# A change to a kernel

A Trainium2 kernel in raw Bass. Each change is traced through the code before it is run; then its result is given, and at the end why.

## The inputs

From the reference program:

~~~python
D_MODEL = 1024
BATCH = 1
SEQ = 512
DEPTH = 2
GRID_W = 64
CTX_LEN = 256
N_Q_HEADS = 8
N_KV_HEADS = 2
HEAD_DIM = 64
ATTN_WIDTH = N_Q_HEADS * HEAD_DIM
KV_WIDTH = N_KV_HEADS * HEAD_DIM
Q_BLOCK = 128
ROPE_THETA = 10000.0
POOL_WINDOWS = (2, 4, 8, 16)
N_POOL_GROUPS = 4
POOL_GROUP_DIM = 128
POOL_WIDTH = N_POOL_GROUPS * POOL_GROUP_DIM
MIX_IN_WIDTH = ATTN_WIDTH + 2 * KV_WIDTH + POOL_WIDTH
MIX_OUT_WIDTH = ATTN_WIDTH + POOL_WIDTH
CONV_WIDTH = D_MODEL
CONV_K = 3
N_EXPERTS = 16
EXPERT_FF = 1024
CAPACITY_FACTOR = 2
NORM_EPS = 1e-6
DEEPNORM_ALPHA = (2 * DEPTH) ** 0.25
DEEPNORM_BETA = (8 * DEPTH) ** -0.25
LRU_WIDTH = D_MODEL // 2
LRU_BLOCKS = 8
LRU_BLOCK = LRU_WIDTH // LRU_BLOCKS
CONV_WIDTH_2 = 4
LRU_C = 8.0
RET_HEADS = 8
RET_DIM = 64
RET_WIDTH = RET_HEADS * RET_DIM
RET_CHUNK = 128
RET_THETA = 10000.0
AB_IN = 2 * LRU_WIDTH + 4 * RET_WIDTH
AB_OUT = LRU_WIDTH + RET_WIDTH
NSA_HEADS = 16
NSA_KV_GROUPS = 4
NSA_HEAD_DIM = 64
CMP_LEN = 32
SLC_LEN = 64
def setup_inputs(seed=0):
    out = dict(first_inputs(seed))
    for name, value in second_inputs(seed + 1).items():
        if name != "x":
            out[name + "_2"] = value
    return out
def setup_inputs(seed=0):
    import zlib
    import numpy as np
    out = dict(_drawn_inputs(seed))
    spreads = {}
    factors = {'ctx': 8.0,
     'c_ctx': 3.017,
     'b_mod': 5.708,
     'q_norm_g': 8.0,
     'k_norm_g': 8.0,
     'pool_scale': 8.0,
     'attn_norm_2': 5.291,
     'gate_a_b_2': 8.0,
     'gate_x_b_2': 8.0,
     'cmp_pe_k_2': 64.0,
     'cmp_pe_v_2': 64.0,
     'ffn_norm_2': 5.931,
     'final_norm_2': 32.632}
    for name, (base, spread) in spreads.items():
        noise = np.random.default_rng([zlib.crc32(name.encode()), seed]).standard_normal(out[name].shape)
        drawn = base * np.exp(spread * noise) if base else spread * noise
        out[name] = __import__('jax').numpy.asarray(drawn.astype(out[name].dtype))
    for name, factor in factors.items():
        out[name] = (out[name] * factor).astype(out[name].dtype)
    return out
~~~

## The kernel

This version passes the check below. Parts that the changes do not touch are left out, as marked.

~~~python
from contextlib import ExitStack
from itertools import islice
import numpy as np
import concourse.bass as bass
from concourse import mybir
F32 = mybir.dt.float32
F32R = mybir.dt.float32r
ALU = mybir.AluOpType
ACT = mybir.ActivationFunctionType
AX = mybir.AxisListType.X
P = 128
D = 1024
S = 512
NT = S // P
NC = D // P
CTX = 256
DH = 64
E = 16
# ... lines 19 to 21 left out
EPS = 1e-6
ALPHA = 4.0 ** 0.25
NEG = -1e30
N_CMP = (S - 32) // 16 + 1
HALF = 512
# ... lines 27 to 36 left out
    bn_stats = bn_aggr = dma_start = then_inc = wait_ge = skip
# ... lines 38 to 42 left out
        self.eng, self.n, self.seen = eng, 0, {}
    def wait_ge(self, sem, value):
        if value > self.seen.get(sem.name, 0):
            self.seen[sem.name] = value
            self.eng.wait_ge(sem, value)
    def last(self):
        return self.sem, self.n
    def mark(self, *names):
        self.n += 1
        for name in names:
            self.k.note(name, self.sem, self.n)
        return self.sem, 1
    def end(self, stage):
        self.k.note(("end", stage, self.name), self.sem, self.n)
# ... lines 57 to 59 left out
        self.place = {}
        self.begin()
    def begin(self):
        self.holder, self.turn = [None] * 8, {}
    def take(self, T, job, ring=(0, 8), n=1):
        lo, hi = ring
        at = -(-self.turn.get(ring, 0) // n) * n
        self.turn[ring] = at + n
        i = lo + at % (hi - lo)
        for b in range(i, i + n):
            if self.holder[b] is not None:
                freed = self.k.every("free", *self.holder[b])
                assert freed or self.k.counting, self.holder[b]
                for sem, value in freed:
                    T.wait_ge(sem, value)
            self.holder[b] = job
        self.place[job] = (i, n)
        return self.of(job)
    def of(self, job):
        i, n = self.place[job]
        return self.ap[:, i, :] if n == 1 else self.ap[:, i:i + n, :]
class Arena:
    def __init__(self, nc, offset, words):
        self.nc, self.offset, self.words, self.at, self.made = nc, offset, words, 0, 0
    def place(self, at, shape, dtype=F32):
        n = int(np.prod(shape))
        self.made += 1
        v = self.nc.alloc_sbuf_tensor_at(f"scratch{self.made}", [P, n], dtype, offset=self.offset + 4 * at)[:, :]
        if len(shape) == 2:
            v = v.rearrange("p (a b) -> p a b", a=shape[0])
        elif len(shape) == 3:
            v = v.rearrange("p (a b c) -> p a b c", a=shape[0], b=shape[1])
        return v
# ... lines 93 to 109 left out
        self.holder = {}
# ... lines 111 to 139 left out
        self.holder[i] = key
# ... lines 141 to 158 left out
        for key, src, _ in self.plan:
# ... lines 160 to 163 left out
        key, src, take = self.plan[i]
# ... lines 165 to 168 left out
    def hi(self, A, i):
        view, hi, lo = self.views(i)
        A.wait_ge(*self.k.at("landed", self.plan[i][0]))
        A.wait_ge(*self.k.at("unit used", self.n0 + i - 2))
        act(A, hi, view, ACT.Copy, ("unit hi", self.n0 + i))
    def lo(self, V, i):
        view, hi, lo = self.views(i)
        key = self.plan[i][0]
# ... lines 177 to 183 left out
def tt(V, out, a, b, op, *names):
    V.wait_ge(*V.last())
    V.eng.tensor_tensor(out, a, b, op).then_inc(*V.mark(*names))
# ... lines 187 to 192 left out
def stt(V, out, a, s, b, op0, op1, *names):
    V.wait_ge(*V.last())
    V.eng.scalar_tensor_tensor(out, a, s, b, op0, op1).then_inc(*V.mark(*names))
# ... lines 196 to 198 left out
def recip(V, out, in_, *names):
    V.wait_ge(*V.last())
    V.eng.reciprocal(out, in_).then_inc(*V.mark(*names))
def fill(V, out, value, *names):
    V.wait_ge(*V.last())
    V.eng.memset(out, value).then_inc(*V.mark(*names))
def copy(V, out, in_, *names):
    V.wait_ge(*V.last())
    V.eng.tensor_copy(out, in_).then_inc(*V.mark(*names))
def act(A, out, in_, fn, *names, **kw):
    A.wait_ge(*A.last())
    A.eng.activation(out, in_, fn, **kw).then_inc(*A.mark(*names))
# ... lines 211 to 215 left out
def mm(T, out, lhsT, rhs, start, stop, *names):
    ins = T.eng.matmul(out, lhsT, rhs, start=start, stop=stop)
    if names:
        ins.then_inc(*T.mark(*names))
# ... lines 220 to 272 left out
        self.T, self.V, self.A, self.G, self.Y = (
            Lane(self, n, self.sem(f"{n}_done")) for n in ("pe", "dve", "act", "pool", "sync"))
        self.psum = Psum(self, ctx.enter_context(nc.psum_tensor("psum", [P, 8, HALF], F32))[:, :, :])
# ... lines 276 to 279 left out
        self.ident = self.consts[:, 0:P]
# ... lines 281 to 286 left out
        place = self.arena.place
# ... lines 288 to 305 left out
    def at(self, *name):
        got = self.table.get(name)
        if got is None:
            assert self.counting or name[0] == "unit used" and name[1] < 0, name
            return self.T.sem, 0
        assert len(got) == 1, name
        return got[0]
# ... lines 313 to 318 left out
        if key not in self.load_sems:
# ... lines 320 to 323 left out
        self.note(("loaded", key), sem, 16 * len(pairs))
# ... lines 325 to 338 left out
def chunk_units(name, w, c0, c1, n0, n1):
    plan = []
    for p0 in range(c0, c1, 8):
        p1 = min(p0 + 8, c1)
# ... lines 343 to 350 left out
def feature_bank(k, T, units, i, j, x, job, last, ring=(0, 8), chunk=None):
    hi, lo = units.ready(T, i)
    s = slice(j * P, (j + 1) * P)
    bank = k.psum.take(T, job, ring)
# ... lines 355 to 361 left out
def feature_pe(k, T, units, x, job, chunk=None):
    at = 0
# ... lines 364 to 368 left out
def token_pe(k, T, units, tiles, job, width, total, ring=(0, 8), between=None):
    banks = []
    c0 = 0
    for i in range(len(units)):
        hi, lo = units.ready(T, i)
# ... lines 374 to 400 left out
    def act(self, A):
        k, m = self.k, self.mods[0]
        A.wait_ge(*k.at("cond zero"))
        A.wait_ge(*k.at("loaded", "cond"))
        for i in range(2):
            act(A, m["cond"][:, :, i], m["raw"][:, i, :], ACT.Silu, ("cond", i))
class Modulation(Nothing):
# ... lines 408 to 411 left out
        self.key = ("mod", layer)
        self.steps = self.HALVES
    def pool(self, G):
        d, cols = self.k.dram, self.m["bias_cols"]
# ... lines 416 to 421 left out
    def products(self, T, j, ring=None):
# ... lines 423 to 426 left out
        bank = k.psum.take(T, (*self.key, j), ring or self.ring)
# ... lines 428 to 434 left out
    def sums(self, T, i, ring=None):
# ... lines 436 to 438 left out
        bank = k.psum.take(T, (*self.key, "sum", i), ring or self.ring)
# ... lines 440 to 443 left out
    def part_out(self, lane, j, before=None):
# ... lines 445 to 453 left out
    def sum_out(self, V, i):
        k = self.k
        V.wait_ge(*k.at("full", *self.key, "sum", i))
        bank = k.psum.of((*self.key, "sum", i)).rearrange("p (n g r) -> p n r g", n=4, g=4)
        cols = self.m["cols"][:, 4 * i:4 * i + 4, :]
# ... lines 459 to 527 left out
def spread_pe(k, T, key, diag, ring=(0, 7)):
    for half in range(2):
        T.wait_ge(*k.at("diag", key))
        T.wait_ge(*k.at("ones"))
        bank = k.psum.take(T, (key, "spread", half), ring)
# ... lines 533 to 535 left out
class PostNorm(Nothing):
    alone, reader = False, None
    POOLED = NT - 2
    def __init__(self, k, key, gate_cols, gain_name, bias_name, layer):
        self.k, self.key, self.gate_cols, self.layer = k, key, gate_cols, layer
        self.names = gain_name, bias_name
        self.row, self.diag = k.arena(D), k.arena(NC, P)
# ... lines 543 to 557 left out
    def combine(self, V, t, half):
        k = self.k
        job = (self.key, "out", t, half)
        zb = self.z_of(t, half)
        V.wait_ge(*k.at("full", *job))
        tt(V, zb, k.psum.of(job), self.row[:, half * HALF:(half + 1) * HALF], ALU.mult, ("free", *job))
        stt(V, zb, k.h[:, t, half * HALF:(half + 1) * HALF], ALPHA, zb, ALU.mult, ALU.add, (self.key, "sum", t, half))
        return zb
    def z_of(self, t, half=None):
        z = self.z[:, t % self.z.shape[1], :]
        return z if half is None else z[:, half * HALF:(half + 1) * HALF]
    def stats(self, V, t):
        k = self.k
        b = t % self.mv.shape[1]
        if t >= self.z.shape[1]:
            V.wait_ge(*k.at("full", self.reader, "turn", t - self.z.shape[1], 1))
            V.wait_ge(*k.at(self.key, "norm", t - self.z.shape[1]))
        for half in range(2):
            x = self.combine(V, t, half)
            V.wait_ge(*V.last())
            V.eng.bn_stats(self.st[:, t % 2, half, :], x).then_inc(*V.mark())
        V.wait_ge(*V.last())
        V.eng.bn_aggr(self.mv[:, b, :], self.st[:, t % 2, :, :]).then_inc(*V.mark())
        inverse_root_a(V, self.r[:, b, :], self.mv[:, b, 1:2], 1.0, (self.key, "var", t))
    def finish(self, V, t):
        b = t % self.mv.shape[1]
        V.wait_ge(*self.k.at(self.key, "root", t))
        recip(V, self.r[:, b, :], self.r[:, b, :])
        stt(V, self.mv[:, b, 1:2], self.mv[:, b, 0:1], -1.0, self.r[:, b, :], ALU.mult, ALU.mult, (self.key, "shift", t))
    def gained(self, V, t):
        k = self.k
        V.wait_ge(*k.at(self.key, "norm", t))
        if t == 0:
            V.wait_ge(*k.at("loaded", f"{self.key}_gain"))
        tt(V, k.h[:, t, :], self.normed(t), self.gain, ALU.mult, (self.key, "gained", t))
        if t >= self.POOLED or self.alone:
            tt(V, k.h[:, t, :], k.h[:, t, :], self.bias, ALU.add, (self.key, "h", t))
    def normed(self, t):
        self.k.V.wait_ge(*self.k.at(self.reader, "h split", t))
        return self.k.h[:, t, :]
    def root_act(self, A, t):
        r = self.r[:, t % self.mv.shape[1], :]
        A.wait_ge(*self.k.at(self.key, "var", t))
        act(A, r, r, ACT.Sqrt, (self.key, "root", t))
    def norm_act(self, A, t):
        b = t % self.mv.shape[1]
        self.root_act(A, t)
        A.wait_ge(*self.k.at(self.key, "shift", t))
        self.normal(A, t, self.r[:, b, :], self.mv[:, b, 1:2])
# ... lines 607 to 611 left out
    def norm_pool(self, G, t):
        k = self.k
        if t < self.POOLED:
            G.wait_ge(*k.at(self.key, "gained", t))
# ... lines 616 to 646 stand in the diff
            names = [("free", *job)] + ([(self.key, "norm", t)] if half else [])
            act(A, self.z_of(t, half), self.k.psum.of(job), ACT.Identity, *names, scale=scale, bias=bias)
class InPlaceNorm(PostNorm):
    POOLED = 0
    def z_of(self, t, half=None):
        z = self.k.h[:, t, :]
        return z if half is None else z[:, half * HALF:(half + 1) * HALF]
    def combine(self, V, t, half):
        k = self.k
        job = (self.key, "out", t, half)
        zb = self.z_of(t, half)
        part = self.z[:, t % 2, half * HALF:(half + 1) * HALF]
        V.wait_ge(*k.at("full", *job))
        tt(V, part, k.psum.of(job), self.row[:, half * HALF:(half + 1) * HALF], ALU.mult, ("free", *job))
        stt(V, zb, zb, ALPHA, part, ALU.mult, ALU.add, (self.key, "sum", t, half))
        return zb
    def half_stats(self, V, t, half):
        x = self.combine(V, t, half)
        V.wait_ge(*V.last())
        V.eng.bn_stats(self.st[:, t, half, :], x).then_inc(*V.mark())
    def moments(self, V, t):
        V.wait_ge(*V.last())
        V.eng.bn_aggr(self.mv[:, t, :], self.st[:, t, :, :]).then_inc(*V.mark())
        inverse_root_a(V, self.r[:, t, :], self.mv[:, t, 1:2], 1.0, (self.key, "var", t))
    def normal(self, A, t, scale, bias):
        for q in range(2):
            A.wait_ge(*self.k.at("full", self.reader, "turn", t, q))
        super().normal(A, t, scale, bias)
def project_out_sync(k, Y, key, w):
    for half in range(2):
        k.ring.load(Y, (key, half), rows(w, 0, NC, half * HALF, (half + 1) * HALF))
def project_out_tile(k, T, key, xT, t, ring=(0, 7), halves=(0, 1)):
    for half in halves:
        T.wait_ge(*k.at("landed", (key, half)))
        w = k.ring.pieces[(key, half)]
        job = (key, "out", t, half)
        bank = k.psum.take(T, job, ring)
# ... lines 684 to 688 left out
class MixerOut(Nothing):
    def __init__(self, k, key, before, m, w, xT, gain, bias, layer, heads=False, rest=None):
        self.k, self.key, self.before, self.w, self.xT, self.heads = k, key, before, w, xT, heads
        self.norm = PostNorm(k, key, m["cols"][:, 16:24, 0], gain, bias, layer)
        self.next = None
        self.rest = rest
    def sync(self, Y):
# ... lines 696 to 699 left out
        own = self.w[0:HALF].rearrange("(i g d) n -> i d g n", i=2, g=4)
        for half in range(2):
# ... lines 702 to 731 left out
    def act(self, A):
        self.k.fence(A, self.before)
        self.norm.spread(A, 0)
        for t in range(NT - 1):
            self.norm.norm_act(A, t)
            self.next.split_act(A, t)
            for q in range(2):
                self.next.turned_out(A, t, q)
            self.next.part_out(A, t)
        for q in range(2):
            self.next.turned_out(A, NT - 1, q)
        self.norm.root_act(A, NT - 1)
        A.end(self.key)
        self.next.exp_act(A)
        self.norm.normal_act(A, NT - 1)
        self.next.split_act(A, NT - 1)
# ... lines 748 to 779 left out
class SplitMixerOut(MixerOut):
    def __init__(self, k, key, conv, m, w, gain, bias, layer, base):
        at = k.arena.at
        super().__init__(k, key, conv.KEY, m, w, conv.yT, gain, bias, layer)
        k.arena.at = at
        self.norm = InPlaceNorm(k, key, m["cols"][:, 16:24, 0], gain, bias, layer)
        place, units = k.arena.place, conv.units
        self.spare = units.n0 + len(units) - 2
        self.x = [place(k.unit_region + self.spare % 2 * SLOT, (NC, S), F32R), place(base, (NC, S), F32R)]
        self.high = [place(base + 3 * NC * S, (NC, HALF), F32R), place(base + NC * S + 2 * D, (NC, HALF), F32R)]
# ... lines 790 to 793 left out
        k, (key, c) = self.k, self.chunks(i)
# ... lines 795 to 797 left out
        k, (key, c) = self.k, self.chunks(i)
# ... lines 799 to 809 left out
    def tile(self, T, t, half, between=None):
        k, job = self.k, (self.key, "out", t, half)
        low = k.ring.low_pieces[(self.key, half)]
        bank = k.psum.take(T, job, (0, 7))
# ... lines 814 to 822 left out
    def turn(self, T, t):
# ... lines 824 to 895 left out
def rotate(V, x0, x1, out0, out1, cos, sin, tmp, shape, read=(), done=()):
    n, heads, half = shape
# ... lines 898 to 915 left out
class AttnInputs(Nothing):
    KEY = "attn in"
    KV, FILL, TURN, Q = (0, 3), (2, 4), (0, 2), (4, 8)
    NK = (CTX + S) // P
    PAD = 16
    def __init__(self, k, m, first, cat):
        self.k, self.m, self.first = k, m, first
# ... lines 923 to 927 left out
        self.kn, self.st = k.arena(self.NK, P), k.arena(48)
# ... lines 929 to 931 left out
        self.square = k.arena.place(cat + 4 * S, (2 * HALF,))
        self.half = k.arena.place(cat + 6 * S, (2, HALF))
        first.parts = self.inv
# ... lines 935 to 998 left out
        banks = [k.psum.take(T, ("q", "in", h), self.Q, 2) for h in range(2)]
# ... lines 1000 to 1033 left out
        for half in range(2):
# ... lines 1035 to 1072 left out
        at = 0 if what == "k" else 16 + 16 * what[1]
        return self.st[:, at:at + n]
    def root(self, A, what, n):
        s = self.stat(what, n)
        A.wait_ge(*self.k.at("mean square", what))
        act(A, s, s, ACT.Sqrt, ("root", what))
    def dve(self, V):
        k, m, f = self.k, self.m, self.first
        cols = m["cols"]
        for i in range(2):
            self.kv_units.lo(V, i)
        for half in range(2):
# ... lines 1085 to 1097 left out
        st = self.stat("k", 12)
# ... lines 1099 to 1102 left out
        st = st.rearrange("p (t h) -> p t h", h=2).unsqueeze(3).to_broadcast([P, self.NK, 2, DH])
# ... lines 1104 to 1144 left out
class Attention(Nothing):
# ... lines 1146 to 1152 left out
        k.arena.at = inputs.heads_end
# ... lines 1154 to 1163 left out
    def pool(self, G):
# ... lines 1165 to 1170 left out
        for g in range(4):
# ... lines 1172 to 1178 left out
            means, own = x.dbl[:, (g + 1) % 2, 0:S], x.pad[:, g, PAD:PAD + S]
# ... lines 1180 to 1189 left out
        last = len(self.steps)
# ... lines 1191 to 1209 left out
        for i, bank, at, n0, n1 in ((0, 0, 0, 0, 512), (1, 1, 256, 0, 256), (1, 2, 0, 256, self.N), (0, 1, 0, 512, self.N)):
# ... lines 1211 to 1229 left out
    def turned(self, lane, n, i, k0):
        k = self.k
        g, t = self.steps[n]
        job = ("pt", n, i, k0)
        lane.wait_ge(*k.at("full", *job))
        if n >= 2:
            lane.wait_ge(*k.at("turned used", n - 2))
        PT = self.PT[n % 2]
        if k0 == 0:
            evac(lane, PT[:, i, 0:4, :], k.psum.of(job).rearrange("p (a b) -> p a b", a=4), ("free", *job))
        else:
            evac(lane, PT[:, :, 4:6, :], k.psum.of(job).rearrange("p (h a b) -> p h a b", h=2, a=2), ("free", *job))
# ... lines 1242 to 1244 left out
        for job in ((n, 0, 0), (n, 0, 4), (n, 1, 0)):
# ... lines 1246 to 1248 left out
        bank = k.psum.of(("values", g))
# ... lines 1250 to 1258 left out
    def act(self, A):
# ... lines 1260 to 1262 left out
        last = len(self.steps)
        for n in range(last + 3):
            if 2 <= n < last + 2:
                self.turned(A, n - 2, 0, 0)
            if n < last:
# ... lines 1268 to 1271 left out
                for i in range(2):
                    act(A, self.prob[:, b, i, :], self.score_view(n)[:, i, :], ACT.Exp,
                        *([("exp", n), ("free", "scores", n)] if i else []),
                        bias=self.neg[:, b, i:i + 1], scale=1.0, accum_out=self.sum[:, b, i:i + 1])
# ... lines 1276 to 1279 left out
            if (g := self.pool_step(n - 1)) is not None:
                A.wait_ge(*k.at("full", "p out", g))
                act(A, self.m["catT"][:, 4 + g, :], k.psum.of(("p out", g)), ACT.Copy, ("free", "p out", g),
                    scale=self.p_scale[:, g:g + 1])
# ... lines 1284 to 1290 left out
        last = len(self.steps)
# ... lines 1292 to 1303 left out
    def normalise(self, V, n):
        b = n % self.BUFS
        sm, pr = self.sum[:, b, :], self.prob[:, b]
# ... lines 1307 to 1313 left out
        job = (key, "turn", c)
        bank = k.psum.take(T, job)
        for t in range(NT):
            tr(T, k, bank[:, t * P:(t + 1) * P], src[:, t, c * P:(c + 1) * P], *([("full", *job)] if t == NT - 1 else []))
class ShortConv(Nothing):
    KEY = "conv"
    def __init__(self, k, m, experts):
        self.k, self.m, self.experts, self.before = k, m, experts, experts.end_key
# ... lines 1322 to 1324 left out
        k.arena.at = experts.work_at
# ... lines 1326 to 1329 left out
        self.norm = experts.norm
        self.gain, self.bias, self.scale, self.shift = (k.arena.place(experts.cols_at + 8 * i, (NC,)) for i in range(4))
        w = k.dram["w_conv_in"]
        plans = [column_units(("conv_in", part), w, part * D, (part + 1) * D) for part in (1, 2, 0)]
        self.units = Units(k, [u for three in zip(*plans) for u in three])
        k.arena.at = top
# ... lines 1336 to 1341 left out
    def pe(self, T):
        k = self.k
        banks = []
        for t in range(NT):
            T.wait_ge(*k.at(self.before, "norm", t))
            for c in range(2 * t + 2):
                first = t if c < 2 * t else 0
# ... lines 1349 to 1390 left out
    def scales(self, V):
        k, cols = self.k, self.m["cols"]
# ... lines 1393 to 1407 left out
    def dve(self, V):
# ... lines 1409 to 1419 left out
        V.wait_ge(*k.at("loaded", "conv_taps"))
# ... lines 1421 to 1440 left out
    def taken(self, V, i):
# ... lines 1442 to 1447 left out
        stt(V, y, z[:, b, 1:S + 1], self.taps[:, 1, i:i + 1], y, ALU.mult, ALU.add)
        stt(V, y, z[:, b, 2:S + 2], self.taps[:, 2, i:i + 1], y, ALU.mult, ALU.add)
    def gate(self, V, i):
        k, y = self.k, self.yT[:, i, :]
# ... lines 1452 to 1459 stand in the diff
    def __init__(self, k, layer, m, before, rest=None):
        self.k, self.layer, self.before, self.rest = k, layer, before, rest
        self.key = ("experts", layer)
        self.end_key = f"scatter{layer}"
        cols = m["cols"]
        self.shift, self.scale, self.gate_cols = cols[:, 24:32, 0], cols[:, 32:40, 0], cols[:, 40:48, 0]
        place, at = k.arena.place, k.arena.at
        self.xeT = place(at, (E // 2, NC, P))
        self.high = place(at, (E // 2, NC, P), F32R)
        if not k.ring.lent:
            k.ring.lent = [(place(at + 2 * NC * P + i * SLOT, [SLOT]), k.sem(f"lent_slot{i}_landed")) for i in range(LENT_SLOTS)]
        self.diag = place(at, (NC, P))
        low = at + NC * E * CAP
        small = low + 2 * D + 64
        self.aff, self.rank, self.slot_gate, self.mx, self.best = (
# ... lines 1475 to 1480 stand in the diff
        self.h_parts = [place(parts + i * NT * D, (NT, D), F32R) for i in range(2)]
        self.slotsT = place(parts, (8, S), F32R)
        onehot = parts + 2 * NT * D
        w = onehot + D
# ... lines 1485 to 1506 left out
    def low_of(self, pair):
        return self.low[min(pair // 2, 2)][:, pair % 2 if pair < 4 else pair - 4, :]
    def order(self):
        jobs = [(t, half) for t in range(NT) for half in range(2)]
        for e in range(E):
# ... lines 1512 to 1517 left out
            if e == 2:
                yield "gates", (0, 1)
            if e in (3, 5):
                yield "rows", (e + 1) // 2
                yield "gates", (0, (e + 1) // 2)
# ... lines 1523 to 1528 stand in the diff
                yield "flip", e
            if e in (7, 8):
                yield from (("slots", t) for t in (2 * e - 14, 2 * e - 13))
            if e == 8:
                yield from (("gates", (1, pr)) for pr in range(4))
# ... lines 1534 to 1544 stand in the diff
        job = (key, "turn", t, q)
        bank = k.psum.take(T, job, (0, 7))
        for i in range(4):
            tr(T, k, bank[:, i * P:(i + 1) * P], self.source.z_of(t)[:, long_chunk(4 * q + i)], *([("full", *job)] if i == 3 else []))
    def router_dve(self, V):
        k = self.k
        gain, bias = self.norm_cols
        V.wait_ge(*k.at("loaded", f"router{self.layer}"))
# ... lines 1553 to 1561 left out
        V.eng.tensor_tensor_scan(self.triangle, k.ones, k.ident, 0.0, ALU.mult, ALU.add).then_inc(*V.mark((self.key, "triangle")))
# ... lines 1563 to 1568 left out
    def rows_w_dve(self, V):
        k, key = self.k, self.key
        V.wait_ge(*k.at("full", key, "rows"))
# ... lines 1572 to 1574 left out
    def logits_pe(self, T, t):
        k, key = self.k, self.key
        T.wait_ge(*k.at(key, "router"))
        for q in range(2):
            T.wait_ge(*k.at("free", key, "turn", t, q))
# ... lines 1580 to 1640 left out
    def sync(self, Y):
# ... lines 1642 to 1659 left out
        Y.wait_ge(*k.at(self.end_key, "back", 1, NT - 1, 1))
        self.norm.pool_loads(Y)
        k.ring.narrow()
    def pe(self, T):
        k, key = self.k, self.key
        T.wait_ge(*k.at(key, "aff"))
# ... lines 1666 to 1681 left out
        for t in range(1, NT):
            mm(T, bank[:, t * E:NT * E], k.ones, chosen[:, 0:(NT - t) * E], False, t == NT - 1,
               *([("full", key, "rank")] if t == NT - 1 else []))
        self.rows_pe(T, 0)
# ... lines 1686 to 1695 stand in the diff
        for c in range(NC):
            act(A, self.diag[:, c, :], k.ident, ACT.Copy, *([("diag", self.end_key)] if c == NC - 1 else []),
                scale=self.gate_cols[:, c:c + 1])
        if self.rest:
            self.rest.rest_act(A)
        for half in range(2):
            A.wait_ge(*k.at("full", self.end_key, "spread", half))
            act(A, self.row[:, half * HALF:(half + 1) * HALF], k.psum.of((self.end_key, "spread", half)), ACT.Copy,
                ("free", self.end_key, "spread", half))
        self.rows_act(A, 0)
# ... lines 1706 to 1726 stand in the diff
    def nothing(self, lane, e):
        pass
    def dve(self, V):
        k, key = self.k, self.key
        mx, aff = self.mx, self.aff
# ... lines 1732 to 1741 left out
        for i in range(CAP // 8):
            V.wait_ge(*V.last())
            V.eng.max(best, src).then_inc(*V.mark())
            V.wait_ge(*V.last())
            V.eng.match_replace(work, best, src, -1.0).then_inc(*V.mark(*([(key, "marked")] if i == CAP // 8 - 1 else [])))
# ... lines 1747 to 1761 left out
        for t in range(self.source.POOLED):
            V.wait_ge(*k.at(self.before, "h", t))
        for t in range(NT):
# ... lines 1765 to 1779 stand in the diff
        V.end(self.end_key)
    def pool(self, G):
        k = self.k
        G.wait_ge(*k.at(self.end_key, "back", 0, NT - 1, 1))
        if self.conv:
            self.conv.load_norm(G)
# ... lines 1786 to 1794 stand in the diff
           self.k.slot_ids.unsqueeze(1).to_broadcast([P, e1 - e0, CAP]),
           self.rank[:, t, 8 * g + e0:8 * g + e1].unsqueeze(2).to_broadcast([P, e1 - e0, CAP]), ALU.is_equal,
           (self.key, "onehot", g, t, e0))
    def rows_pe(self, T, p):
        k, key = self.k, self.key
        own = slice(p * P, (p + 1) * P)
        for half in range(2):
            job = (key, "rows", p, half)
            bank = k.psum.take(T, job, (0, 8) if p else self.ROUTING)
            for t in range(NT):
                T.wait_ge(*k.at(key, "onehot", 0, t, 2 if p else 0))
                T.wait_ge(*k.at(key, "h hi", t))
                T.wait_ge(*k.at(key, "h split", t))
# ... lines 1808 to 1811 left out
    def turned_pe(self, T, p):
        k, key = self.k, self.key
        for q in range(2):
            T.wait_ge(*k.at("free", key, "rows", p, q))
# ... lines 1816 to 1819 left out
    def rows_out(self, lane, p, half):
        job = (self.key, "rows", p, half)
        lane.wait_ge(*self.k.at("full", *job))
        if p >= 2:
            lane.wait_ge(*self.k.at(self.key, "y split", 2 * p - 3))
# ... lines 1825 to 1850 left out
    def gather_pe(self, T, c):
# ... lines 1852 to 1854 left out
        for t in range(NT):
            T.wait_ge(*k.at(self.key, "onehot", 1, t, 0))
# ... lines 1857 to 1859 left out
                   *([("full", *job)] if end else []))
    def gates_pe(self, T, job):
        k, key = self.k, self.key
# ... lines 1863 to 1868 stand in the diff
               t == 0, t == NT - 1, *([("full", key, "gates", *job)] if t == NT - 1 else []))
    def gates_dve(self, V, job):
        k, key = self.k, self.key
# ... lines 1872 to 1878 stand in the diff
            T.wait_ge(*k.at("free", key, "gather", NC - 1))
            job = (key, "slots", t, g)
            bank = k.psum.take(T, job)
# ... lines 1882 to 1894 left out
    def up_pe(self, T, e):
        k, key = self.k, self.key
        for c in (range(NC) if e == 8 else ()):
            T.wait_ge(*k.at("free", key, "gather", c))
        for w in ("w_exp_gate", "w_exp_up"):
            bank = k.psum.take(T, (key, w, e))
            for c in range(NC):
                if w == "w_exp_gate" and c % 4 == 0 and e in (0, 2, 4, 6):
                    T.wait_ge(*k.at("free", key, "pair", e // 2, c // 4))
# ... lines 1904 to 1951 left out
    def y_parts(self, e):
        q, pair = slice(64 * (e % 2), 64 * (e % 2) + 64), e // 2
# ... lines 1954 to 1956 left out
    def flip_act(self, A, e):
        k, key = self.k, self.key
        A.wait_ge(*k.at("full", key, "hid", e))
        if e >= 2:
            A.wait_ge(*k.at("full", key, "down", e - 2))
        act(A, self.hidT[:, e % 2], k.psum.of((key, "hid", e)).rearrange("p (a b) -> p a b", a=4), ACT.Copy, ("free", key, "hid", e))
        if e:
# ... lines 1964 to 1976 stand in the diff
        k, key = self.k, self.key
        q = slice(64 * (e % 2), 64 * (e % 2) + 64)
        V.wait_ge(*k.at("full", key, "down", e))
# ... lines 1980 to 2023 stand in the diff
        V.wait_ge(*k.at("full", *name))
        if i == 0:
            stt(V, hv, hv, ALPHA, k.psum.of(name), ALU.mult, ALU.add, ("free", *name), (self.end_key, "back", *job))
        else:
            tt(V, hv, hv, k.psum.of(name), ALU.add, ("free", *name), (self.end_key, "back", *job))
class Normed:
# ... lines 2030 to 2036 left out
    def square(self, A, t):
        A.wait_ge(*self.k.at(self.before, "h", t))
        act(A, self.junk, self.k.h[:, t, :], ACT.Square, (self.key, "square", t), accum_out=self.r[:, t:t + 1])
    def mean(self, V, t0, t1):
        V.wait_ge(*self.k.at(self.key, "square", t1 - 1))
        inverse_root_a(V, self.r[:, t0:t1], self.r[:, t0:t1], 1.0 / D, (self.key, "mean", t1 - 1))
    def root(self, A, t0, t1):
        A.wait_ge(*self.k.at(self.key, "mean", t1 - 1))
        act(A, self.r[:, t0:t1], self.r[:, t0:t1], ACT.Sqrt, (self.key, "root", t1 - 1))
    def diagonals(self, V, t0, t1):
        k = self.k
        V.wait_ge(*k.at(self.key, "root", t1 - 1))
# ... lines 2049 to 2054 stand in the diff
        if t:
            self.turn_pe(T, t - 1)
        if t == NT - 1:
            self.turn_pe(T, t)
    def turn_pe(self, T, t):
        k = self.k
        T.wait_ge(*k.at(self.key, "diag", t))
# ... lines 2062 to 2074 left out
    def hi(self, A, t):
        k = self.k
        A.wait_ge(*k.at("loaded", "norm_gains"))
        for c in range(NC):
            job = (self.key, "turn", t, c // 4)
            A.wait_ge(*k.at("full", *job))
            act(A, self.dst[0][:, c, t * P:(t + 1) * P], k.psum.of(job)[:, c % 4 * P:(c % 4 + 1) * P], ACT.Copy,
                (self.key, "hi", t, c), scale=self.gain[:, c:c + 1])
# ... lines 2083 to 2090 left out
    def lo(self, V, t):
        k = self.k
        V.wait_ge(*k.at("loaded", "norm_gains"))
# ... lines 2094 to 2101 left out
    def chunks_pe(self, T):
        k = self.k
        banks = [k.psum.take(T, (self.key, "turn", c)) for c in range(NC)]
        for t in range(NT):
            T.wait_ge(*k.at(self.key, "diag", t))
            for c in range(NC):
                self.turned(T, banks[c][:, t * P:(t + 1) * P], t, c, *([("full", self.key, "turn", c)] if t == NT - 1 else []))
# ... lines 2109 to 2171 left out
    def act(self, A):
        self.k.fence(A, self.before)
        self.after.units.hi(A, 0)
        for t in range(NT):
            self.after.tile_act(A, t)
        A.end(self.key)
    def pool(self, G):
        G.end(self.key)
class SplitOut(ResidualOut):
    def __init__(self, k, key, before, w, xT):
        super().__init__(k, key, before, w, xT, pairs=True)
    def places(self, x_at, high_at):
# ... lines 2184 to 2254 left out
    def act(self, A):
        self.k.fence(A, self.before)
        self.input_hi(A, 1)
        for i in range(4):
            self.weights_hi(A, i)
        self.input_hi(A, 2)
        self.input_hi(A, 3)
        for i in range(4, 8):
            self.weights_hi(A, i)
        self.input_hi(A, 0)
        self.after.units.hi(A, 0)
        for t in range(NT):
            self.after.tile_act(A, t)
        A.end(self.key)
class Swiglu(Nothing):
    GROUP = 12
    def __init__(self, k, layer, before, ring):
        d = k.dram
        self.k, self.key, self.before, self.after = k, f"ffn{layer}", before, None
        mark = k.arena.at
# ... lines 2275 to 2280 left out
        for f0 in range(0, NF, self.GROUP):
# ... lines 2282 to 2284 left out
            down = [Units(k, chunk_units(("w2", layer, half), w2, f0, f1, half * HALF, (half + 1) * HALF)) for half in range(2)]
# ... lines 2286 to 2338 left out
    def gate_act(self, A, f0, n, b, before):
        k = self.k
        gate = self.up_job(f0, n - 1, b)
# ... lines 2342 to 2399 left out
class Recurrent(Nothing):
    KEY = "ab_out"
    QKVG = ("q", "k", "v", "g")
    LOW, HIGH = (0, 4), (4, 8)
    FILL, O, TURNED = (0, 2), (2, 3), (3, 4)
# ... lines 2405 to 3120 left out
    def last(self, n):
        t, a, branch, r, heads = self.units[n]
        return branch == 2 and r + heads == 4
# ... lines 3124 to 3241 left out
    def act(self, A):
        k = self.k
        k.fence(A, SparseInputs.KEY)
        last = len(self.units)
        for n in range(last + 4):
            if n >= 4 and self.last(n - 4):
                self.values_out(A, *self.units[n - 4][:2])
            if n < last:
                self.exps(A, n)
            if 2 <= n < last + 2:
                self.turned(A, n - 2, 0)
                if self.late(n - 2):
                    self.turned(A, n - 2, 1)
        A.end(self.KEY)
# ... lines 3256 to 3467 left out
def kernel(**inputs):
# ... lines 3469 to 3491 left out
    for name, v in a.items():
        v = np.ascontiguousarray(v)
        arrays[f"in_{name}"] = v
        dram[name] = nc.dram_tensor(f"in_{name}", v.shape, F32, kind="ExternalInput").ap()
# ... lines 3496 to 3499 left out
~~~

## The check

Each version is built for the chip and then run in the instruction-level simulator with its race detector on. The run must end, and the outputs must be finite and agree with the reference within bounds. A version can fail by a data race, a semaphore race, a deadlock, NaN or inf, wrong values, a read of memory that it has not written, or a refusal by the build. The simulator fills memory that was never written with NaN and refuses most reads of bytes that still belong to an earlier tile.

## Change 1, to the kernel above

~~~diff
--- before.py
+++ after.py
@@ -616,31 +616,53 @@
             G.wait_ge(*G.last())
             G.eng.tensor_tensor(k.h[:, t, :], k.h[:, t, :], self.bias, ALU.add).then_inc(*G.mark((self.key, "h", t)))
 class SumNorm(PostNorm):
-    POOLED = NT - 1
     def normed(self, t):
         return self.z_of(t)
     def __init__(self, k, key, memory, gain_name, bias_name, layer):
         self.k, self.key, self.layer = k, key, layer
         self.names = gain_name, bias_name
         self.gain, self.bias, self.z = memory.gain, memory.bias, memory.z
-        self.st, self.mv, self.r = memory.st, memory.mv, memory.r
+        self.st, self.mv, self.r, self.eps = memory.st, memory.mv, memory.r, memory.eps
+    def moments(self, V, t):
+        b = t % 2
+        for half in range(2):
+            x = self.combine(V, t, half)
+            V.wait_ge(*V.last())
+            V.eng.bn_stats(self.st[:, b, half, :], x).then_inc(*V.mark())
+        V.wait_ge(*V.last())
+        V.eng.bn_aggr(self.mv[:, b, :], self.st[:, b, :, :]).then_inc(*V.mark((self.key, "var", t)))
+    def centre(self, V, t):
+        k = self.k
+        V.wait_ge(*k.at("loaded", f"{self.key}_gain"))
+        for half in range(2):
+            job, s = (self.key, "out", t, half), slice(half * HALF, (half + 1) * HALF)
+            stt(V, k.h[:, t, s], k.psum.of(job), self.mv[:, t % 2, 0:1], self.gain[:, s], ALU.subtract, ALU.mult, ("free", *job))
+    def settle(self, V, t):
+        k, r = self.k, self.r[:, t % 2, :]
+        V.wait_ge(*k.at(self.key, "root", t))
+        recip(V, r, r)
+        stt(V, k.h[:, t, :], k.h[:, t, :], r, self.bias, ALU.mult, ALU.add, (self.key, "h", t))
+    def quick_root(self, A, t):
+        A.wait_ge(*self.k.at(self.key, "epsilon"))
+        A.wait_ge(*self.k.at(self.key, "var", t))
+        act(A, self.r[:, t % 2, :], self.mv[:, t % 2, 1:2], ACT.Sqrt, (self.key, "root", t), bias=self.eps, scale=1.0)
     def combine(self, V, t, half):
         job = (self.key, "out", t, half)
         V.wait_ge(*self.k.at("full", *job))
         return self.k.psum.of(job)
     def norms_dve(self, V, after=None):
         for t in range(NT):
-            self.stats(V, t)
-            self.finish(V, t)
             if not after:
+                self.stats(V, t)
+                self.finish(V, t)
                 continue
-            if t == NT - 1:
-                after.mean(V, 0, 1)
+            self.moments(V, t)
+            self.centre(V, t)
             if t:
-                self.gained(V, t - 1)
+                after.inverse(V, t - 1)
+            self.settle(V, t)
         if after:
-            after.diagonals(V, 0, 1)
-            self.gained(V, NT - 1)
+            after.inverse(V, NT - 1)
     def normal(self, A, t, scale, bias):
         for half in range(2):
             job = (self.key, "out", t, half)
@@ -1452,8 +1474,8 @@
         V.wait_ge(*k.at("full", "conv", "b", i))
         tt(V, y, y, k.psum.of(("conv", "b", i)), ALU.mult, ("free", "conv", "b", i), ("conv y", i))
 class Experts(Nothing):
-    PARTS = ((0, 4), (4, 6), (6, 8))
-    AHEAD = 6
+    PARTS = ((0, 4), (4, 6))
+    AHEAD = 4
     BESIDE = (3, 4, 4, 5, 6, 6, 7, 7)
     conv = None
     ROUTING = (0, 3)
@@ -1475,6 +1497,7 @@
             place(small, (NT, E)), place(small + 64, (NT, E)), place(small + 128, (E,)), place(small + 144, (NT,)),
             place(small + 152, (8,)))
         self.st, self.mv, self.r = place(small + 160, (2, 2, 6)), place(small + 184, (2, 2)), place(small + 192, (2, 1))
+        self.eps = place(small + 192, (8,))[:, 4:5]
         self.norm_cols = [place(small + 200 + 8 * i, (NC,)) for i in range(2)]
         self.turned_scale, self.turned_shift = (place(small + 216 + 8 * i, (NC,)) for i in range(2))
         parts = small + 232
@@ -1523,6 +1546,8 @@
             yield from (("gather", c) for c in range(NC) if self.BESIDE[c] == e)
             if e in (3, 5):
                 yield "turned", (e + 1) // 2
+            if e == E - 1:
+                yield from (("plus", j) for j in jobs[:2])
             if e:
                 yield "down", e - 1
             if e:
@@ -1534,11 +1559,12 @@
             if 9 <= e <= 12:
                 yield from (("back", (0, *j)) for j in jobs[2 * (e - 9):2 * (e - 8)])
             if e in (13, 14):
-                yield from (("back", (1, *j)) for j in jobs[4 * (e - 13):4 * (e - 12)])
-        yield from (("plus", j) for j in jobs[:2])
+                yield from (("back", (1, *j)) for j in (jobs[:5] if e == 13 else jobs[5:]))
+        yield from (("plus", j) for j in jobs[2:self.AHEAD])
         yield "down", E - 1
-        yield from (("plus", j) for j in jobs[2:self.AHEAD])
-        yield from (("back", (2, *j)) for j in jobs)
+        for i in range(0, 2 * NT, 2):
+            yield from (("near", j) for j in jobs[i:i + 2] if i < self.AHEAD)
+            yield from (("back", (2, *j)) for j in jobs[i:i + 2])
     def turn_pe(self, T, t, q):
         k, key = self.k, self.key
         T.wait_ge(*k.at(self.before, "sum", t, q))
@@ -1686,10 +1712,10 @@
         self.turned_pe(T, 0)
         for what, e in self.order():
             {"slots": self.slots_pe, "up": self.up_pe, "down": self.down_pe, "gates": self.gates_pe, "flip": self.flip_pe,
-             "rows": self.rows_pe, "turned": self.turned_pe, "gather": self.gather_pe, "plus": self.plus_pe, "back": self.back_pe}[what](T, e)
+             "rows": self.rows_pe, "turned": self.turned_pe, "gather": self.gather_pe, "plus": self.plus_pe, "near": self.near_pe, "back": self.back_pe}[what](T, e)
         T.end(self.end_key)
         if self.after:
-            self.after.chunks_pe(T)
+            self.after.early_pe(T)
     def act(self, A):
         k, key = self.k, self.key
         A.wait_ge(*k.at("full", self.before, "out", NT - 1, 1))
@@ -1706,21 +1732,20 @@
         self.turned_act(A, 0)
         for what, e in self.order():
             {"slots": self.slots_act, "up": self.up_act, "flip": self.flip_act, "rows": self.rows_act, "turned": self.turned_act}.get(what, self.nothing)(A, e)
-        self.down_act(A, E - 1)
         after = self.after
         for t in range(NT):
-            if after and t == NT - 1:
-                A.wait_ge(*k.at("end", self.end_key, "pe"))
-                after.square(A, 0)
-            self.norm.norm_act(A, t)
+            if not after:
+                self.norm.norm_act(A, t)
+                continue
+            self.norm.quick_root(A, t)
+            if t:
+                after.diagonal(A, t - 1)
+            else:
+                after.units.hi(A, 0)
+            after.square(A, t)
+            after.quick_root(A, t, self.eps)
         if after:
-            after.root(A, 0, 1)
-            after.square(A, 1)
-            after.square(A, 2)
-            after.units.hi(A, 0)
-            after.root(A, 1, 3)
-            after.square(A, 3)
-            after.root(A, 3, 4)
+            after.diagonal(A, NT - 1)
             after.chunks_act(A)
             after.units.hi(A, 1)
         A.end(self.end_key)
@@ -1765,15 +1790,14 @@
             self.is_slot(V, 0, t, 2, E // 2)
         for t in range(NT):
             self.is_slot(V, 1, t, 0, E // 2)
+        if self.after:
+            fill(V, self.norm.eps, EPS, (self.end_key, "epsilon"))
         for what, e in self.order():
             {"slots": self.slots_dve, "up": self.up_dve, "down": self.down_dve, "gates": self.gates_dve, "rows": self.rows_dve, "turned": self.turned_dve,
              "gather": self.gather_dve, "back": self.back_dve}.get(what, self.nothing)(V, e)
         after = self.after
         self.norm.norms_dve(V, after)
         if after:
-            for t0, t1 in ((1, 3), (3, 4)):
-                after.mean(V, t0, t1)
-                after.diagonals(V, t0, t1)
             after.units.lo(V, 0)
             after.chunks_dve(V)
             after.units.lo(V, 1)
@@ -1786,9 +1810,6 @@
         G.wait_ge(*k.at(self.end_key, "back", 1, NT - 1, 1))
         if self.after:
             k.loads(G, "norm_gains", k.norm_gains)
-            G.wait_ge(*k.at("loaded", f"{self.end_key}_gain"))
-            for t in range(NT):
-                self.norm.norm_pool(G, t)
         G.end(self.end_key)
     def is_slot(self, V, g, t, e0, e1):
         tt(V, self.onehot[g][:, t, e0 * CAP:e1 * CAP].rearrange("p (e j) -> p e j", j=CAP),
@@ -1863,6 +1884,15 @@
         g, pr = job
         bank = k.psum.take(T, (key, "gates", *job))
         pair = 4 * g + pr
+        if pair == E // 2 - 1:
+            for e in range(2):
+                for half in range(2):
+                    for t in range(NT):
+                        end = t == NT - 1
+                        mm(T, bank[64 * half:64 * half + 64, 2 * e:2 * e + 2],
+                           self.onehot[g][:, t, pr * P + 64 * e:pr * P + 64 * e + 64].bitcast(F32), self.aff[:, t, 2 * pair:2 * pair + 2],
+                           t == 0, end, *([("full", key, "gates", *job)] if end and e and half else []))
+            return
         for t in range(NT):
             T.wait_ge(*k.at(key, "onehot", g, t, 0 if g or pr == 0 else 2))
             mm(T, bank[:, 0:2], self.onehot[g][:, t, pr * P:(pr + 1) * P].bitcast(F32), self.aff[:, t, 2 * pair:2 * pair + 2],
@@ -1872,7 +1902,8 @@
         g, pr = job
         pair = 4 * g + pr
         V.wait_ge(*k.at("full", key, "gates", *job))
-        copy(V, self.slot_gate[:, 2 * pair:2 * pair + 2], k.psum.of((key, "gates", *job))[:, 0:2], ("free", key, "gates", *job))
+        own = slice(0, 4, 3) if pair == E // 2 - 1 else slice(0, 2)
+        copy(V, self.slot_gate[:, 2 * pair:2 * pair + 2], k.psum.of((key, "gates", *job))[:, own], ("free", key, "gates", *job))
     def slots_pe(self, T, t):
         k, key = self.k, self.key
         for g in range(2):
@@ -1964,13 +1995,9 @@
             self.down_act(A, e - 1)
     def down_act(self, A, e):
         k, key = self.k, self.key
+        if e >= E - 2:
+            return
         hi, lo, y, gate = self.y_parts(e)
-        if e == E - 1:
-            for half in range(2):
-                s = slice(4 * half, 4 * half + 4)
-                A.wait_ge(*k.at(key, "y", e, half))
-                act(A, hi[:, s], y[:, s], ACT.Copy, (key, "y hi", e, half), scale=gate)
-            return
         A.wait_ge(*k.at("free", key, "down", e))
         act(A, hi, y, ACT.Copy, (key, "y hi", e), scale=gate)
     def down_dve(self, V, e):
@@ -1980,44 +2007,66 @@
         for half in range(2):
             V.wait_ge(*k.at("free", self.end_key, "spread", half))
             rows_, cols = slice(64 * half, 64 * half + 64), slice(half * HALF, (half + 1) * HALF)
-            tt(V, self.y[q, cols], k.psum.of((key, "down", e))[rows_, :], self.row[rows_, cols], ALU.mult, (key, "y", e, half),
-               *([("free", key, "down", e)] if half else []))
+            names = [(key, "y", e, half)] + ([("free", key, "down", e)] if half else [])
+            out, bank, row = self.y[q, cols], k.psum.of((key, "down", e))[rows_, :], self.row[rows_, cols]
+            if e >= E - 2:
+                stt(V, out, bank, self.slot_gate[rows_, e:e + 1], row, ALU.mult, ALU.mult, *names)
+            else:
+                tt(V, out, bank, row, ALU.mult, *names)
+        if e >= E - 2:
+            return
         hi, lo, y, gate = self.y_parts(e)
-        if e == E - 1:
-            for half in range(2):
-                s = slice(4 * half, 4 * half + 4)
-                V.wait_ge(*k.at(key, "y hi", e, half))
-                stt(V, lo[:, s], y[:, s], gate, hi[:, s].bitcast(F32), ALU.mult, ALU.subtract, (key, "y split", e, half))
-            return
         V.wait_ge(*k.at(key, "y hi", e))
         stt(V, lo, y, gate, hi.bitcast(F32), ALU.mult, ALU.subtract, (key, "y split", e))
     def back_pe(self, T, job):
         k = self.k
         i, t, half = job
+        if i == len(self.PARTS):
+            name = (self.end_key, "out", t, half)
+            if 2 * t + half >= self.AHEAD:
+                self.plus_pe(T, (t, half))
+                if t < NT - 1:
+                    self.near_pe(T, (t, half))
+            T.wait_ge(*k.at(self.key, "y", E - 1, half))
+            mm(T, k.psum.of(name), self.slotsT[:, E // 2 - 1, t * P:(t + 1) * P].bitcast(F32), self.y[:, half * HALF:(half + 1) * HALF],
+               False, True, ("full", *name))
+            return
         p0, p1 = self.PARTS[i]
-        T.wait_ge(*k.at(self.key, "y split", 2 * p1 - 1, *([half] if p1 == E // 2 else [])))
+        if i and t == NT - 1:
+            p1 += 1
+        T.wait_ge(*k.at(self.key, "y split", 2 * p1 - 1))
         T.wait_ge(*k.at("free", self.key, "slots", t, 0))
         T.wait_ge(*k.at("free", self.key, "slots", t, 1))
-        last = i == len(self.PARTS) - 1
-        name = (self.end_key, "out", t, half) if last else (self.end_key, "part", *job)
-        if last and 2 * t + half >= self.AHEAD:
-            self.plus_pe(T, (t, half))
-        bank = k.psum.of(name) if last else k.psum.take(T, name)
+        name = (self.end_key, "part", *job)
+        self.pairs_pe(T, k.psum.take(T, name), p0, p1, t, half, True, ("full", *name))
+    def near_pe(self, T, job):
+        t, half = job
+        T.wait_ge(*self.k.at(self.key, "y split", E - 3))
+        self.pairs_pe(T, self.k.psum.of((self.end_key, "out", t, half)), E // 2 - 2, E // 2 - 1, t, half, False)
+    def pairs_pe(self, T, bank, p0, p1, t, half, first, *names):
         for pair in range(p0, p1):
             s = self.slotsT[:, pair, t * P:(t + 1) * P]
             end = pair == p1 - 1
-            mm(T, bank, s, self.high[:, pair, 4 * half:4 * half + 4, :], pair == p0 and not last, False)
-            mm(T, bank, s, self.low_of(pair)[:, half * HALF:(half + 1) * HALF], False, end, *([("full", *name)] if end else []))
+            mm(T, bank, s, self.high[:, pair, 4 * half:4 * half + 4, :], pair == p0 and first, False)
+            mm(T, bank, s, self.low_of(pair)[:, half * HALF:(half + 1) * HALF], False, end and bool(names), *(names if end else ()))
     def plus_pe(self, T, job):
         k = self.k
         t, half = job
         T.wait_ge(*k.at(self.end_key, "back", 1, t, half))
-        bank = k.psum.take(T, (self.end_key, "out", t, half))
+        i = 2 * t + half
+        if i == 0:
+            self.first_bank = k.psum.turn[0, 8]
+        own = {4: 7, 5: 3, 6: 2, 7: 6}.get(i)
+        if own is None:
+            bank = k.psum.take(T, (self.end_key, "out", t, half))
+        else:
+            b = (self.first_bank + own) % 8
+            bank = k.psum.take(T, (self.end_key, "out", t, half), (b, b + 1))
         mm(T, bank, k.ident, k.h[:, t, half * HALF:(half + 1) * HALF], True, False)
     def back_dve(self, V, job):
         k = self.k
         i, t, half = job
-        if i == len(self.PARTS) - 1:
+        if i == len(self.PARTS):
             return
         name = (self.end_key, "part", *job)
         hv = k.h[:, t, half * HALF:(half + 1) * HALF]
@@ -2049,6 +2098,29 @@
         recip(V, self.r[:, t0:t1], self.r[:, t0:t1])
         for t in range(t0, t1):
             ts(V, self.diag[:, t, :], k.ident, self.r[:, t:t + 1], None, ALU.mult, None, (self.key, "diag", t))
+    def quick_root(self, A, t, eps):
+        act(A, self.r[:, t:t + 1], self.r[:, t:t + 1], ACT.Sqrt, (self.key, "root", t), bias=eps, scale=1.0 / D)
+    def inverse(self, V, t):
+        V.wait_ge(*self.k.at(self.key, "root", t))
+        recip(V, self.r[:, t:t + 1], self.r[:, t:t + 1], (self.key, "inverse", t))
+    def diagonal(self, A, t):
+        A.wait_ge(*self.k.at(self.key, "inverse", t))
+        act(A, self.diag[:, t, :], self.k.ident, ACT.Copy, (self.key, "diag", t), scale=self.r[:, t:t + 1])
+    def early_pe(self, T):
+        k, n = self.k, self.k.psum.turn[0, 8]
+        places = [(n + c) % 8 for c in range(NC)]
+        tile_of = [k.psum.holder[b][2] for b in places]
+        banks = {}
+        for t in range(NT):
+            T.wait_ge(*k.at(self.key, "diag", t))
+            for c, b in enumerate(places):
+                if tile_of[c] > t + 1:
+                    continue
+                first = t
+                if c not in banks:
+                    banks[c], first = k.psum.take(T, (self.key, "turn", c), (b, b + 1)), 0
+                for u in range(first, t + 1):
+                    self.turned(T, banks[c][:, u * P:(u + 1) * P], u, c, *([("full", self.key, "turn", c)] if u == NT - 1 else []))
     def turned(self, T, out, t, c, *names):
         mm(T, out, self.k.h[:, t, c * P:(c + 1) * P], self.diag[:, t, :], True, True, *names)
     def tile_pe(self, T, t):
~~~

### Trace

1. Hunks in diff order.
   - `SumNorm`: drops `POOLED`, takes `memory.eps`, and gains `moments`, `centre`, `settle` and `quick_root`, which touch `st`, `mv`, `r`, `h` and the "out" banks.
   - `Experts`: `PARTS` becomes two parts, `AHEAD` becomes 4, and a one-word `eps` is added.
   - `order`: moves "plus", splits the "back" jobs 5/3 and adds "near".
   - `pe` calls `early_pe`. `act` and `dve` interleave the norms with `after`'s norm. `pool` loses the bias adds.
   - Pair 7 gates are computed on both partition halves. `down_act` and `down_dve` skip the hi/lo split for experts 14 and 15.
   - `back_pe`, `near_pe`, `pairs_pe` and `plus_pe` get new sums and chosen banks.
   - `Normed`: `quick_root`, `inverse`, `diagonal`, `early_pe`.

2. Does `eps` share words? `r` is at small+192 and has 2 words. `eps` is word 4 of the place at small+192, so small+196. `norm_cols` starts at small+200. It is disjoint. `fill` notes `(end_key, "epsilon")`, and `quick_root` waits on it under `self.key` before ScalarE reads the bias. The later `after.quick_root` follows on the same queue. A [P,1] bias is legal.

3. Pair 7 gates. The branch drops the onehot waits. `order` yields gates (1,0), (1,1), (1,2), (1,3), and (1,0) waits `"onehot", 1, t, 0` for every t on the same PE queue, so (1,3) is covered. For e=0 the columns 0:2 get the slots of expert 14 on rows 0:64 and again on 64:128; for e=1 it is columns 2:4. Expert 14 wants column 0 and expert 15 wants 2+1=3, and `slice(0, 4, 3)` selects 0 and 3. Each group ends before the next `start`. The Trainium skill's PSUM page says `first_mm` clears bits and not data, so finished columns survive.

4. Down for 14 and 15. The output is `y[q]`, and the bank, `slot_gate` and `row` all use `rows_`, so the input partitions match. Both halves of `slot_gate` are filled by step 3. Is `y[0:64]` still being read for e=12? VectorE waited on "y hi" 12 and did its own split before e=14; expert 13 does the same for 15. ScalarE returns at once for 14 and 15. Nothing printed still waits on "y hi" or "y split" 14 or 15.

5. Coverage of pairs. Part 0 holds 0..3 and part 1 holds 4,5, plus 6 when t=3. Jobs 6 and 7 (t=3) fall in e=14, after down 13, so "y split" 13 can arrive. For t<3, `near_pe` adds pair 6: jobs 0..3 from `order`, 4 and 5 inside `back_pe`. Pair 7 is the last fp32 matmul, waiting `"y", E - 1, half`, and VectorE order puts expert 14 before it. Every pair is counted once. `plus_pe` starts each "out" group and the rest of that group use False.

6. Banks. With f = `first_bank`: plus0 takes f, plus1 f+1, down 14 and hid 15 take f+2 and f+3, plus2 f+4, plus3 f+5, down 15 f+6, while up 15 held f+6 and f+7 before. Jobs 4..7 take f+7, f+3, f+2, f+6. All eight are distinct. `take` with ring `(b, b + 1)` yields b and waits for the "free" of its holder. The last holder is down 15, freed by `down_dve`, which does not need an "out" bank freed. No cycle.

7. `early_pe`. `turn[0, 8]` is f+7, so the tiles of places c=0..7 are 2,0,0,3,2,1,1,3. At t=0, c=1,2,5,6 are taken; at t=1, c=0,4; at t=2, c=3,7. Taking a bank of tile 1 at t=0 needs `centre(1)`, which VectorE issues before `inverse(0)`, already required by diag 0. At t=2, `centre(3)` precedes `inverse(2)`. New banks back-fill u from 0, and the last u is 3 for every c. Leaving `turn` unmoved equals adding 8 modulo 8.

8. Cross waits. VectorE: moments0, centre0, settle0 (norm root 0), moments1, centre1, inverse0 (after root 0), settle1 (norm root 1). ScalarE: norm root 0, units hi 0, square 0, after root 0, norm root 1, diagonal 0, square 1. Each wait points backward. The end is inverse3, then diagonal3. `mv` and `r` have two slots: `settle(t)` waits root t before `moments(t+2)` rewrites `mv`, and root t+2 waits var t+2, later than settle t on VectorE.

9. Arithmetic: (x − mean)·gain, then times 1/sqrt(var+eps) plus bias, equals the old norm. `centre` overwrites `h` only after "full" of its out job, which follows the `plus` matmul that reads it. Gain is waited, and the removed pool path also used the bias on that same wait.

10. The path without `after`. ShortConv's first bank may now be f+7, held by tile 2. Can tile 2 wait on the convolution? `stats` waits for a reader only when t reaches `z.shape[1]`. `SumNorm` has no printed reader, so such a name would already fail `at`'s assert in the passing code; that points to four z slots. The norm then runs free of PE, and the take only delays.

11. Removed wait: `A.wait_ge(*k.at("end", self.end_key, "pe"))` stood before `after.square`. Now `junk`, `r`, `diag` and unit 0's hi are written while PE still reads `slotsT`, `high`, `low` and `y` for later tiles. Do these share words? The placements of `junk` and `diag` are in left-out lines, so no overlap can be shown. Units hi keeps its own "landed" and "unit used" waits. This stays an open risk.

12. Bank handoff, gate layout, pair coverage and cross-engine order all close. The riskiest new access is ScalarE's early write of `after.junk` beside PE's back matmuls. Its data input is closed by `self.k.at(self.before, "h", t)`, but its place is not printed. If it fails, a data race there is met first. The printed lines favour a pass.

Verdict before the run: it passes the check (chance of passing: 66 in 100).

### Result

The version passed the check. It also gave the right result on a Trainium2 chip.

## Why change 1 passed

A near version was refused by the build:

~~~text
AssertionError: SBUF tensor scratch57_108 offset=126088 not aligned to 32
  line 3506, in build: stages = plan(k, out)
  line 3475, in plan: experts = Experts(k, layer, m, f"mixout{layer}", None if layer else rest)
  line 1500, in __init__: self.eps = place(small + 194, (1,))
  line 87, in place: v = self.nc.alloc_sbuf_tensor_at(f"scratch{self.made}", [P, n], dtype, offset=self.offset + 4 * at)[:, :]
~~~

From that version to this one:

~~~diff
--- before.py
+++ after.py
@@ -1498,5 +1498,5 @@
             place(small + 152, (8,)))
         self.st, self.mv, self.r = place(small + 160, (2, 2, 6)), place(small + 184, (2, 2)), place(small + 192, (2, 1))
-        self.eps = place(small + 194, (1,))
+        self.eps = place(small + 192, (8,))[:, 4:5]
         self.norm_cols = [place(small + 200 + 8 * i, (NC,)) for i in range(2)]
         self.turned_scale, self.turned_shift = (place(small + 216 + 8 * i, (NC,)) for i in range(2))
~~~

The place closest to breaking is where `self.eps` is put. The message gives the rule: an SBUF tensor's offset must be "aligned to 32". The printed code does not state it.

The near version used `place(small + 194, (1,))`, and `place` turns words into bytes with `offset=self.offset + 4 * at`. The refused offset, 126088, is 32 × 3940 + 8, so the build stopped there. Two words lower is 126080, which is 32 × 3940. This version places eight words at `small + 192`, the start `r` already had in the passing kernel, and slices `[:, 4:5]`.

That names word small+196. `r` uses small+192 and small+193, and `norm_cols` begins at small+200, so the eight words end just below it. The two allocations overlap in small+192 and small+193, but no used word is shared.

`fill(V, self.norm.eps, EPS, (self.end_key, "epsilon"))` writes the word, and `quick_root` waits on that name before ScalarE takes it as bias.

The other risk, out banks handed to `early_pe`, holds because `centre` posts `("free", *job)` for tile t+1 before `after.inverse(V, t)`, which the diagonal of tile t needs.

The trace in hindsight. The forecast was right. Steps 6 to 8 decided it, and their numbers recount: eight distinct out banks, tiles 2,0,0,3,2,1,1,3 and only backward waits. Step 2 found the words of `eps` disjoint but did not test how the builder aligns an offset, the one thing that refused the near version. Steps 10 and 11 rested on left-out lines: the number of `z` slots, and the places of `junk` and `diag`. The pass settles step 11's doubt for the simulator, whose race detector reported nothing. The chip result was right too, which shows no harm in that run but does not prove the order.

To carry over. When a change puts a small new tensor at a hand-computed SBUF offset, check its byte offset against the builder's 32-byte alignment as well as its overlap with neighbours. If it is a slice of an aligned block laid over another tensor, check that the used words differ.
